# A change to a kernel

A Trainium2 kernel in Tile. Each change is traced through the code before it is run; then its result is given, and at the end why.

## The inputs

From the reference program:

~~~python
D_MODEL = 1024
BATCH = 1
SEQ = 4096
DEPTH = 1
N_META = 16
LRU_WIDTH = 1024
LRU_HEADS = 8
LRU_BLOCK = LRU_WIDTH // LRU_HEADS
CONV_WIDTH = 4
LRU_C = 8.0
RET_HEADS = 8
RET_QK_DIM = 64
RET_V_DIM = 128
RET_QK_WIDTH = RET_HEADS * RET_QK_DIM
RET_WIDTH = RET_HEADS * RET_V_DIM
CHUNK = 128
ROPE_BASE = 10000.0
MIX_WIDTH = LRU_WIDTH + RET_WIDTH
SPLIT_SIZES = (LRU_WIDTH, LRU_WIDTH, RET_QK_WIDTH, RET_QK_WIDTH, RET_WIDTH, RET_WIDTH)
IN_WIDTH = sum(SPLIT_SIZES)
EPS = 1e-6
kernel_name = 'hymba_style_rglru_retention_hybrid'
_first_inputs = setup_inputs
_narrow_inputs = setup_inputs
~~~

The reference program's inputs, by name, type and shape:

~~~text
x: float32 [1, 4096, 1024]
meta_tokens: float32 [16, 1024]
norm_gain: float32 [1, 1024]
w_in: float32 [1, 1024, 5120]
conv_w: float32 [1, 4, 1024]
conv_b: float32 [1, 1024]
w_rg: float32 [1, 8, 128, 128]
b_rg: float32 [1, 1024]
w_ig: float32 [1, 8, 128, 128]
b_ig: float32 [1, 1024]
lru_lambda: float32 [1, 1024]
ret_norm_gain: float32 [1, 1024]
w_out: float32 [1, 2048, 1024]
final_norm_gain: float32 [1024]
~~~

## The kernel

This version passes the check below.

~~~python
import math
from contextlib import ExitStack
import numpy as np
import concourse.bass as bass
import concourse.tile as tile
from concourse import mybir
from concourse._compat import with_exitstack
F32 = mybir.dt.float32
F32R = mybir.dt.float32r
AF = mybir.ActivationFunctionType
ALU = mybir.AluOpType
PSUM = bass.MemoryType.PSUM
DRAM = bass.MemoryType.DRAM
P = 128
D = 1024
KT = D // P
SEQ = 4096
NM = 16
NT = SEQ // P
HEADS = 8
QK = 64
VD = 128
EPS = 1e-6
LW = 1024
TB = 512
NBIG = 28
@with_exitstack
def hybrid_kernel(ctx: ExitStack, tc: tile.TileContext, xa, xt, x, meta, w_in, w_out,
                  w_rg, w_ig, vecs, fgain, trig, trigm, mask, dec, ident, out):
    nc = tc.nc
    store = nc.sync
    cpool = ctx.enter_context(tc.tile_pool(name="const", bufs=1))
    big = ctx.enter_context(tc.tile_pool(name="big", bufs=NBIG))
    raws = ctx.enter_context(tc.tile_pool(name="raws", bufs=6))
    dpool = ctx.enter_context(tc.tile_pool(name="dpool", bufs=1, space=DRAM))
    psp = ctx.enter_context(tc.tile_pool(name="psp", bufs=2, space=PSUM))
    acd = ctx.enter_context(ExitStack())
    mp = acd.enter_context(tc.tile_pool(name="mp", bufs=2))
    ydram = [dpool.tile([P, 16, P], F32, name=f"ydram{n}") for n in range(NT)]
    def const(shape, name, src=None, dtype=F32):
        t = cpool.tile(shape, dtype, name=name)
        if src is not None:
            nc.sync.dma_start(out=t, in_=src)
        return t
    vec = const([P, 10, 8], "vec", vecs)
    gain = vec[:, 0, :]
    pm_half = const([P, 8], "pm_half")
    nc.vector.memset(pm_half, -0.5)
    rstd = const([P, NT + 1], "rstd")
    ssum = const([P, NT + 1], "ssum")
    state = const([P, 2, VD], "state")
    es = const([P, NT, 2], "es")
    er = const([P, NT], "er")
    carry = const([P, 4], "carry")
    hist = const([P, 4, 3], "hist")
    hb = const([P, 2, 8], "hb")
    wsc = const([P, 16], "wsc")
    c4 = const([P, 8], "c4")
    cm2 = const([P, 8], "cm2")
    def rsqrt_mean(dst, src, np_, cols, scale):
        nc.gpsimd.tensor_scalar(dst, src, scale, EPS, op0=ALU.mult, op1=ALU.add)
        nc.gpsimd.tensor_tensor(dst, dst, pm_half[:np_, :cols], op=ALU.pow)
    def channel_constants():
        nc.vector.tensor_scalar(hb, vec[:, 2:4, :], 0.5, None, op0=ALU.mult)
        nc.vector.memset(wsc[:, 0:8], 0.5)
        nc.vector.tensor_scalar(wsc[:, 8:16], vec[:, 5, :], 0.5, None, op0=ALU.mult)
        lam = vec[:, 4, :]
        tmp = {}
        for nm in ("ee", "nabs", "z", "zp", "w", "w2", "acc", "ml", "sp"):
            tmp[nm] = const([P, 8], "lam_" + nm)
        ee, nabs, z, zp, w, w2, acc, ml, sp = tmp.values()
        nc.vector.memset(ee, math.e)
        nc.scalar.activation(nabs, lam, AF.Abs)
        nc.vector.tensor_scalar(nabs, nabs, -1.0, None, op0=ALU.mult)
        nc.gpsimd.tensor_tensor(z, ee, nabs, op=ALU.pow)
        nc.vector.tensor_scalar(zp, z, 2.0, None, op0=ALU.add)
        nc.vector.reciprocal(zp, zp)
        nc.vector.tensor_tensor(w, z, zp, op=ALU.mult)
        nc.vector.tensor_tensor(w2, w, w, op=ALU.mult)
        nc.vector.memset(acc, 1.0 / 19.0)
        for n in range(17, 0, -2):
            nc.vector.tensor_tensor(acc, acc, w2, op=ALU.mult)
            nc.vector.tensor_scalar(acc, acc, 1.0 / n, None, op0=ALU.add)
        nc.vector.tensor_tensor(acc, acc, w, op=ALU.mult)
        nc.vector.tensor_scalar(ml, lam, -1.0, 0.0, op0=ALU.mult, op1=ALU.max)
        nc.vector.scalar_tensor_tensor(sp, acc, 2.0, ml, op0=ALU.mult, op1=ALU.add)
        nc.vector.tensor_scalar(c4, sp, 2.0, None, op0=ALU.mult)
        nc.vector.tensor_scalar(cm2, sp, -4.0, None, op0=ALU.mult)
    def split(src, hi, lo, scale=None):
        if scale is None:
            nc.scalar.activation(hi, src, AF.Identity)
            nc.vector.tensor_tensor(lo, src, hi.bitcast(F32), op=ALU.subtract)
        else:
            nc.scalar.activation(hi, src, AF.Identity, scale=scale)
            nc.vector.scalar_tensor_tensor(lo, src, scale, hi.bitcast(F32),
                                           op0=ALU.mult, op1=ALU.subtract)
    def mm3(ps, a, b, start, stop):
        (ah, al), (bh, bl) = a, b
        nc.tensor.matmul(ps, ah, bh, start=start, stop=False)
        nc.tensor.matmul(ps, ah, bl, start=False, stop=False)
        nc.tensor.matmul(ps, al, bh, start=False, stop=stop)
    w_lru = w_in.rearrange("(k p) c -> p k c", p=P)
    idf = None
    def lru_weight(ph, b, kind, fast):
        c0 = kind * LW + (4 * ph + b) * P
        raw = raws.tile([P, KT, P], F32, tag="raw", name="lraw")
        nc.sync.dma_start(out=raw, in_=w_lru[:, :, c0:c0 + P])
        hi = big.tile([P, KT, P], F32R, tag="b", name="lwh")
        lo = big.tile([P, KT, P], F32R, tag="b", name="lwl")
        if fast:
            for k in range(KT):
                split(raw[:, k], hi[:, k], lo[:, k], scale=gain[:, k:k + 1])
        else:
            nc.gpsimd.tensor_tensor(raw, raw, gain.unsqueeze(2).to_broadcast([P, KT, P]), op=ALU.mult)
            split(raw, hi, lo)
        return hi, lo
    def gate_weight(ph):
        raw = raws.tile([P, 2, 4, P], F32, tag="raw", name="graw")
        nc.sync.dma_start(out=raw[:, 0], in_=w_rg[4 * ph:4 * ph + 4].rearrange("h i j -> i h j"))
        nc.sync.dma_start(out=raw[:, 1], in_=w_ig[4 * ph:4 * ph + 4].rearrange("h i j -> i h j"))
        hi = big.tile([P, 2, 4, P], F32R, tag="b", name="gwh")
        lo = big.tile([P, 2, 4, P], F32R, tag="b", name="gwl")
        split(raw, hi, lo)
        return hi, lo
    rws, rxs = {}, {}
    def ret_w(ph, kind, k2):
        if (ph, kind, k2) not in rws:
            raw = raws.tile([P, 2, 512], F32, tag="raw", name="cwraw")
            if kind == 0:
                for s in range(2):
                    c0 = 2048 + 512 * s + 256 * ph
                    nc.sync.dma_start(out=raw[:, :, s * 256:(s + 1) * 256],
                                      in_=w_lru[:, 2 * k2:2 * k2 + 2, c0:c0 + 256])
            else:
                c0 = 2048 + 1024 * kind + 512 * ph
                nc.sync.dma_start(out=raw, in_=w_lru[:, 2 * k2:2 * k2 + 2, c0:c0 + 512])
            hi = big.tile([P, 2, 512], F32R, tag="b", name="cwh")
            lo = big.tile([P, 2, 512], F32R, tag="b", name="cwl")
            for k in range(2):
                split(raw[:, k], hi[:, k], lo[:, k], scale=gain[:, 2 * k2 + k:2 * k2 + k + 1])
            rws[ph, kind, k2] = (hi, lo)
        return rws[ph, kind, k2]
    def ret_x(ph, n):
        if (ph, n) not in rxs:
            if n < 0:
                raw = raws.tile([P, KT, NM], F32, tag="raw", name="mraw")
                nc.sync.dma_start(out=raw, in_=xa[:, :, 0:NM])
                xm = big.tile([P, KT, P], F32R, tag="b", name="xm")
                nc.gpsimd.memset(xm.bitcast(F32), 0.0)
                split(raw, xm[:, :, 0:NM], xm[:, :, 32:32 + NM])
                rxs[ph, n] = xm
            else:
                raw = raws.tile([P, KT, P], F32, tag="raw", name="xraw")
                nc.sync.dma_start(out=raw, in_=xt[n])
                hi = big.tile([P, KT, P], F32R, tag="b", name="xhi")
                lo = big.tile([P, KT, P], F32R, tag="b", name="xlo")
                nc.scalar.activation(hi, raw, AF.Identity)
                nc.gpsimd.tensor_tensor(lo, raw, hi.bitcast(F32), op=ALU.subtract)
                rxs[ph, n] = (hi, lo)
        return rxs[ph, n]
    wst = [[[dpool.tile([P, 2, 512], F32, name=f"wst{h}_{i}_{g}") for g in range(2)] for i in range(8)]
           for h in range(2)]
    hdram = [dpool.tile([P, D], F32, name=f"hdram{n}") for n in range(NT)]
    def stage_w(h, k):
        r = []
        for kk in (k, k + 4):
            t = raws.tile([P, 2, 512], F32, tag="raw", name="sraw")
            r0 = (8 * h + kk) * P
            nc.sync.dma_start(out=t, in_=w_out[r0:r0 + P, :].rearrange("p (c d) -> p c d", c=2))
            nc.gpsimd.tensor_scalar(t, t, wsc[:, 8 * h + kk:8 * h + kk + 1], None, op0=ALU.mult)
            r.append(t)
        (b11, b12), (b21, b22) = [(t[:, 0], t[:, 1]) for t in r]
        def put(i, src):
            store.dma_start(out=wst[h][i][k // 2][:, k % 2, :], in_=src)
        put(1, b11)
        put(2, b21)
        put(3, b22)
        nc.gpsimd.tensor_tensor(b11, b12, b11, op=ALU.subtract)
        put(5, b11)
        nc.gpsimd.tensor_tensor(b12, b22, b12, op=ALU.subtract)
        put(7, b12)
        nc.gpsimd.tensor_tensor(b22, b22, b11, op=ALU.subtract)
        put(6, b22)
        nc.gpsimd.tensor_tensor(b21, b21, b22, op=ALU.subtract)
        put(4, b21)
    wo = {}
    xwp = osp = gb = None
    chain = []
    def load(out_, in_):
        with ExitStack() as st:
            if chain:
                st.enter_context(tc.issue_after(chain.pop().ins))
            chain.append(nc.sync.dma_start(out=out_, in_=in_))
    ORDER = ((1, 0), (6, 1), (7, 2), (5, 3), (2, 0), (4, 2), (3, 3))
    def out_w(h, i, g):
        if (h, i, g) not in wo:
            raw = raws.tile([P, 2, 512], F32, tag="raw", name="oraw")
            load(raw, wst[h][i][g])
            pool = xwp if i in (3, 4) or (i, g) == (2, 1) else big
            hi = pool.tile([P, 2, 512], F32R, tag="b", name="owh")
            lo = pool.tile([P, 2, 512], F32R, tag="b", name="owl")
            split(raw, hi, lo)
            wo[h, i, g] = (hi, lo)
        return wo[h, i, g]
    class Unit:
        def __init__(self, h, n0, n1):
            self.h, self.n, self.y, self.raw = h, (n0, n1), {}, None
        def load(self):
            self.raw = []
            for n in self.n:
                t = raws.tile([P, 2, 4, P], F32, tag="raw", name="yraw")
                load(t, ydram[n][:, 8 * self.h:8 * self.h + 8, :].rearrange("p (g k) t -> p g k t", g=2))
                self.raw.append(t)
        def operand(self, i):
            if self.raw is None:
                self.load()
            (a11, a12), (a21, a22) = [(t[:, 0], t[:, 1]) for t in self.raw]
            if i == 6:
                self.s1 = osp.tile([P, 4, P], F32, name="s1")
                nc.vector.tensor_tensor(self.s1, a21, a22, op=ALU.add)
                nc.vector.tensor_tensor(a21, a11, a21, op=ALU.subtract)
                nc.vector.tensor_tensor(a11, self.s1, a11, op=ALU.subtract)
            elif i == 3:
                nc.vector.tensor_tensor(a12, a12, a11, op=ALU.subtract)
            src = {1: a11, 6: a11, 7: a21, 5: getattr(self, "s1", None), 2: a12, 4: a22, 3: a12}[i]
            t = big.tile([P, 2, 4, P], F32R, tag="b", name="yop")
            split(src, t[:, 0], t[:, 1])
            self.y[i] = t
    def residual(u):
        u.r = []
        for n in u.n:
            t = raws.tile([P, D], F32, tag="raw", name="xres")
            load(t, hdram[n])
            u.r.append(t)
    def late_unit(u):
        return u.h == 1 and u.n[1] == NT - 1
    def product(u, i, b):
        if i == 1:
            u.g = [psp.tile([P, 512], F32, tag=t, name=f"o{t}") for t in "abcd"]
        if i == 7:
            u.x = [osp.tile([P, D], F32, name=f"h{j}") for j in range(2)]
            if late_unit(u):
                residual(u)
        yt, ps = u.y[i], u.g[b]
        more = i in (2, 3, 4)
        for k in range(4):
            hi, lo = out_w(u.h, i, k // 2)
            ah, al = yt[:, 0, k, :], yt[:, 1, k, :]
            bh, bl = hi[:, k % 2], lo[:, k % 2]
            nc.tensor.matmul(ps, ah, bh, start=k == 0 and not more, stop=False, skip_group_check=more)
            nc.tensor.matmul(ps, ah, bl, start=False, stop=False, skip_group_check=more)
            mm = nc.tensor.matmul(ps, al, bh, start=False, stop=k == 3, skip_group_check=more)
        return mm
    def combine(u, i):
        g = u.g
        if i == 1:
            u.u = osp.tile([P, 512], F32, name="u2")
            nc.scalar.copy(out=u.u, in_=g[0])
            return
        if i == 6:
            return nc.vector.tensor_tensor(u.u, u.u, g[1], op=ALU.add)
        x0, x1 = u.x
        if i == 7:
            return nc.vector.tensor_tensor(x1[:, 512:], u.u, g[2], op=ALU.add)
        add = lambda o, p, q: nc.vector.tensor_tensor(o, p, q, op=ALU.add)
        if i == 5:
            return add(x1[:, 512:], x1[:, 512:], g[3])
        if late_unit(u):
            r0, r1 = u.r
            if i == 2:
                add(r0[:, 512:], r0[:, 512:], u.u)
                add(r1[:, :512], r1[:, :512], u.u)
                add(x1[:, 512:], r1[:, 512:], x1[:, 512:])
                return add(x0[:, :512], r0[:, :512], g[0])
            if i == 4:
                op = add(x1[:, :512], r1[:, :512], g[2])
                finished(u, 1, g[2])
            else:
                op = add(x0[:, 512:], r0[:, 512:], g[3])
                finished(u, 0, g[3])
            return op
        if i == 2:
            return nc.scalar.copy(out=x0[:, :512], in_=g[0])
        if i == 4:
            op = add(x1[:, :512], u.u, g[2])
            finished(u, 1, g[2])
        else:
            op = add(x0[:, 512:], u.u, g[3])
            finished(u, 0, g[3])
        return op
    ending = []
    def finished(u, j, sq):
        t, n = u.x[j], u.n[j]
        if u.h == 0:
            nc.gpsimd.dma_start(out=hdram[n], in_=t, accum_op=ALU.add)
            return
        if not late_unit(u):
            nc.gpsimd.dma_start(out=t, in_=hdram[n], accum_op=ALU.add)
        for c in range(2):
            nc.scalar.activation(sq, t[:, 512 * c:512 * c + 512], AF.Square, accum_out=es[:, n, c:c + 1])
        nc.gpsimd.tensor_scalar(er[:, n:n + 1], es[:, n, 0:1], es[:, n, 1:2], D * EPS,
                                op0=ALU.add, op1=ALU.add)
        nc.gpsimd.tensor_tensor(er[:, n:n + 1], er[:, n:n + 1], pm_half[:, 0:1], op=ALU.pow)
        ending.append((t, n))
    def end(keep=0):
        while len(ending) > keep:
            t, n = ending.pop(0)
            nc.vector.scalar_tensor_tensor(t, t, er[:, n:n + 1], gb, op0=ALU.mult, op1=ALU.mult)
            nc.gpsimd.dma_start(out=out[n * P:(n + 1) * P, :], in_=t)
    steps = []
    for h in range(2):
        for grp in [(0, 2)] + [(2 * v,) for v in range(2, 16)]:
            us = [Unit(h, n, n + 1) for n in grp]
            steps += [(u, i, b) for i, b in ORDER for u in us]
    def sweep():
        ready = 0
        for s, (u, i, b) in enumerate(steps):
            while ready < (2 if s < 2 else min(len(steps), s + 10)):
                v, j, _ = steps[ready]
                if j not in v.y:
                    v.operand(j)
                ready += 1
            if s == 2:
                for j, _ in ORDER:
                    for g in range(2):
                        out_w(0, j, g)
            mm = product(u, i, b)
            if s == 1:
                yield mm
                combine(steps[0][0], 1)
            if s:
                op = combine(u, i)
            if i == 5 or (i, u.n[0]) == (6, 4):
                with tc.issue_after(op.ins):
                    end(2 if i == 6 else 0)
            if u.h == 0 and u.n[1] == NT - 1:
                for g in range(2):
                    out_w(1, i, g)
        end()
    bounds = [0, NM + 2 * P] + [NM + 4 * P + TB * i for i in range(8)]
    ttiles = []
    for i in range(len(bounds) - 1):
        lo_, hi_ = bounds[i], bounds[i + 1]
        ttiles.append((lo_, hi_ - lo_, list(range(max(0, (lo_ - NM) // P), (hi_ - NM) // P))))
    rrow = [dpool.tile([1, TB], F32, name=f"rrow{i}") for i in range(len(ttiles))]
    with ExitStack() as ab:
        tp = ab.enter_context(tc.tile_pool(name="ab_t", bufs=1))
        def stats_tile(n):
            xn = raws.tile([P, D], F32, tag="raw", name="xn")
            if n < 0:
                nc.sync.dma_start(out=xn[:NM], in_=meta)
                nc.scalar.activation(xn[:NM], xn[:NM], AF.Square, accum_out=ssum[:NM, NT:NT + 1])
                rsqrt_mean(rstd[:NM, NT:NT + 1], ssum[:NM, NT:NT + 1], NM, 1, 1.0 / D)
                nc.gpsimd.tensor_copy(out=rstd[32:32 + NM, NT:NT + 1], in_=rstd[:NM, NT:NT + 1])
            else:
                nc.sync.dma_start(out=xn, in_=x[n * P:(n + 1) * P, :])
                nc.scalar.activation(xn, xn, AF.Square, accum_out=ssum[:, n:n + 1])
                rsqrt_mean(rstd[:, n:n + 1], ssum[:, n:n + 1], P, 1, 1.0 / D)
        def stats(i):
            t0, T, tiles = ttiles[i]
            if i == 0:
                stats_tile(-1)
            for n in tiles:
                stats_tile(n)
            if i > 0:
                store.dma_start(out=rrow[i][0, :T].rearrange("(n p) -> p n", p=P),
                                in_=rstd[:, tiles[0]:tiles[-1] + 1])
        def load_rb(ph, i):
            t0, T, tiles = ttiles[i]
            rb = mp.tile([P, TB], F32, tag="rb", name="rb", bufs=2)
            if ph == 0 and i == 0:
                pr = psp.tile([P, TB], F32, tag="c", name="pr")
                nc.tensor.matmul(pr[:, 0:NM], rstd[:NM, NT:NT + 1].to_broadcast([NM, P]), idf[:NM, :NM],
                                 start=True, stop=True)
                for j, n in enumerate(tiles):
                    nc.tensor.matmul(pr[:, NM + j * P:NM + (j + 1) * P],
                                     rstd[:, n:n + 1].to_broadcast([P, P]), idf, start=True, stop=True)
                nc.vector.tensor_copy(out=rb[:, :T], in_=pr[:, :T])
                store.dma_start(out=rrow[i][:, :T], in_=rb[0:1, :T])
            else:
                nc.sync.dma_start(out=rb[:, :T],
                                  in_=rrow[i][:, :T].partition_broadcast(P).rearrange("a b c -> a (b c)"))
            return rb
        def load_x(i, k2):
            t0, T, tiles = ttiles[i]
            raw = raws.tile([P, 2, TB], F32, tag="raw", name="xraw")
            nc.sync.dma_start(out=raw[:, :, :T], in_=xa[:, 2 * k2:2 * k2 + 2, t0:t0 + T])
            hi = big.tile([P, 2, TB], F32R, tag="b", name="xhi")
            lo = big.tile([P, 2, TB], F32R, tag="b", name="xlo")
            if i == 0 and k2 >= 2:
                nc.scalar.activation(hi[:, :, :T], raw[:, :, :T], AF.Identity)
                nc.gpsimd.tensor_tensor(lo[:, :, :T], raw[:, :, :T], hi[:, :, :T].bitcast(F32), op=ALU.subtract)
            else:
                split(raw[:, :, :T], hi[:, :, :T], lo[:, :, :T])
            return hi, lo
        def proj(ps, wt, parts, T):
            whi, wlo = wt
            for k in range(KT):
                hi, lo = parts[k // 2]
                mm3(ps[:, :T], (whi[:, k, :], wlo[:, k, :]), (hi[:, k % 2, :T], lo[:, k % 2, :T]),
                    k == 0, k == KT - 1)
        def block_front(ph, i, b, px, rb, T):
            ch = 4 * ph + b
            xl = mp.tile([P, 3 + TB], F32, tag="xlb", name="xlb", bufs=2)
            if i == 0:
                nc.vector.memset(xl[:, 0:3], 0.0)
            else:
                nc.vector.tensor_copy(out=xl[:, 0:3], in_=hist[:, b, :])
            nc.vector.tensor_tensor(xl[:, 3:3 + T], px[:, :T], rb[:, :T], op=ALU.mult)
            nc.vector.tensor_copy(out=hist[:, b, :], in_=xl[:, T:T + 3])
            xc = mp.tile([P, TB], F32, tag="xc", name="xc", bufs=2)
            head = nc.scalar.activation(xc[:, :T], xl[:, 3:3 + T], AF.Identity,
                                 bias=vec[:, 1, ch:ch + 1], scale=vec[:, 9, ch:ch + 1])
            for j in range(3):
                conv = nc.vector.scalar_tensor_tensor(xc[:, :T], xl[:, j:j + T], vec[:, 6 + j, ch:ch + 1],
                                               xc[:, :T], op0=ALU.mult, op1=ALU.add)
            xch = mp.tile([P, TB], F32R, tag="xch", name="xch", bufs=2)
            xcl = mp.tile([P, TB], F32R, tag="xcl", name="xcl", bufs=2)
            split(xc[:, :T], xch[:, :T], xcl[:, :T])
            return xc, xch, xcl, conv, head
        def block_back(ph, gw, st, T):
            b, xc, xch, xcl, pg, rb = st
            ch = 4 * ph + b
            ps = []
            for g in range(2):
                pgt = psp.tile([P, TB], F32, tag="cd"[g], name="pgt")
                mm3(pgt[:, :T], (gw[0][:, g, b, :], gw[1][:, g, b, :]), (xch[:, :T], xcl[:, :T]), True, True)
                ps.append(pgt)
            sg = tp.tile([P, TB], F32, tag="sg", name="sg", bufs=5)
            tg = mp.tile([P, TB], F32, tag="tg", name="tg", bufs=1)
            nc.vector.tensor_tensor(sg[:, :T], pg[:, :T], rb[:, :T], op=ALU.mult)
            nc.scalar.activation(tg[:, :T], sg[:, :T], AF.Tanh, scale=0.5)
            nc.vector.scalar_tensor_tensor(sg[:, :T], tg[:, :T], 1.0, sg[:, :T], op0=ALU.add, op1=ALU.mult)
            a = tp.tile([P, TB], F32, tag="a", name="a", bufs=4)
            t = tp.tile([P, TB], F32, tag="t", name="t", bufs=4)
            m = tp.tile([P, TB], F32, tag="m", name="m", bufs=4)
            nc.scalar.activation(a[:, :T], ps[0][:, :T], AF.Tanh, bias=hb[:, 0, ch:ch + 1], scale=0.5)
            nc.scalar.activation(m[:, :T], ps[1][:, :T], AF.Tanh, bias=hb[:, 1, ch:ch + 1], scale=0.5)
            nc.scalar.activation(t[:, :T], a[:, :T], AF.Tanh, bias=c4[:, ch:ch + 1], scale=c4[:, ch:ch + 1])
            ex = nc.scalar.activation(a[:, :T], a[:, :T], AF.Exp, bias=cm2[:, ch:ch + 1], scale=cm2[:, ch:ch + 1])
            nc.vector.scalar_tensor_tensor(m[:, :T], m[:, :T], 1.0, xc[:, :T], op0=ALU.add, op1=ALU.mult)
            return b, a, t, m, sg, ex
        def tail_roots(backs, T):
            with tc.issue_after(backs[-1][-1].ins):
                for b, a, t, m, sg, ex in backs:
                    nc.scalar.activation(t[:, :T], t[:, :T], AF.Sqrt, scale=0.25)
        def tail(ph, i, back, T, tiles):
            b, a, t, m, sg, ex = back
            ch = 4 * ph + b
            nc.vector.scalar_tensor_tensor(t[:, :T], a[:, :T], 1.0, t[:, :T], op0=ALU.add, op1=ALU.mult)
            nc.vector.tensor_tensor(m[:, :T], m[:, :T], t[:, :T], op=ALU.mult)
            nc.vector.tensor_tensor_scan(t[:, :T], a[:, :T], m[:, :T],
                                         0.0 if i == 0 else carry[:, b:b + 1],
                                         op0=ALU.mult, op1=ALU.add)
            nc.vector.tensor_copy(out=carry[:, b:b + 1], in_=t[:, T - 1:T])
            nc.vector.tensor_tensor(sg[:, :T], sg[:, :T], t[:, :T], op=ALU.mult)
            o = NM if i == 0 else 0
            for j, n in enumerate(tiles):
                store.dma_start(out=ydram[n][:, ch, :], in_=sg[:, o + j * P:o + (j + 1) * P])
        lw, gws, xparts = {}, {}, {}
        def get_w(ph, b, kind, fast=False):
            if (ph, b, kind) not in lw:
                lw[ph, b, kind] = lru_weight(ph, b, kind, fast)
            return lw[ph, b, kind]
        def get_x(ph, i, k2):
            if (ph, i, k2) not in xparts:
                xparts[ph, i, k2] = load_x(i, k2)
            return xparts[ph, i, k2]
        def get_g(ph):
            if ph not in gws:
                gws[ph] = gate_weight(ph)
            return gws[ph]
        last = len(ttiles) - 1
        prev = None
        backs, tails = [], []
        def finish(prev, conv=None):
            nonlocal backs, tails
            ph, gw, st, Tp, pi_, ptiles = prev
            backs.append(block_back(ph, gw, st, Tp))
            if len(backs) == 4:
                tail_roots(backs, Tp)
                tails = [(ph, pi_, bk, Tp, ptiles) for bk in backs]
                backs = []
            if tails and conv is not None:
                with tc.issue_after(conv.ins):
                    tail(*tails.pop(0))
        for ph in range(2):
            for i, (t0, T, tiles) in enumerate(ttiles):
                if ph == 0 and i == 0:
                    get_x(0, 0, 0)
                    get_w(0, 0, 0, True)
                parts = [get_x(ph, i, k2) for k2 in range(4)]
                if ph == 0 and i == 0:
                    get_w(0, 0, 1, True)
                    idf = const([P, P], "idf", ident)
                    get_w(0, 1, 0)
                    get_w(0, 1, 1)
                    stats(0)
                rb = None
                for b in range(4):
                    px = psp.tile([P, TB], F32, tag="a", name="px")
                    proj(px, get_w(ph, b, 0), parts, T)
                    pg = psp.tile([P, TB], F32, tag="b", name="pg")
                    proj(pg, get_w(ph, b, 1), parts, T)
                    if rb is None:
                        rb = load_rb(ph, i)
                        gw = get_g(ph)
                        if ph == 0 and i == 0:
                            channel_constants()
                    xc, xch, xcl, conv, head = block_front(ph, i, b, px, rb, T)
                    if prev is not None:
                        finish(prev, conv)
                    if b == (1 if i else 2) and ph == 0 and i < last:
                        with tc.issue_after(head.ins):
                            stats(i + 1)
                    if i == last:
                        if ph == 0:
                            if b == 0:
                                get_w(1, 0, 0)
                                get_w(1, 0, 1)
                            elif b == 1:
                                for k2 in range(3):
                                    get_x(1, 0, k2)
                            elif b == 2:
                                get_x(1, 0, 3)
                                get_g(1)
                        else:
                            if b == 0:
                                for k2 in range(3):
                                    ret_w(0, 0, k2)
                            elif b == 1:
                                ret_w(0, 0, 3)
                                ret_x(0, -1)
                            elif b == 2:
                                ret_x(0, 0)
                                ret_w(0, 1, 0)
                    prev = (ph, gw, (b, xc, xch, xcl, pg, rb), T, i, tiles)
                    if ph == 1 and i < 8 and b == 2:
                        stage_w(i // 4, i % 4)
                        for n in range(4 * i, 4 * i + 4):
                            store.dma_start(out=hdram[n], in_=x[n * P:(n + 1) * P, :])
            if ph == 0:
                get_w(1, 1, 0)
                get_w(1, 1, 1)
            else:
                for k2 in range(1, 4):
                    ret_w(0, 1, k2)
        finish(prev)
        while tails:
            tail(*tails.pop(0))
    with ExitStack() as cd:
        tp = cd.enter_context(tc.tile_pool(name="cd_t", bufs=2, reuse_waits="tile"))
        kp = cd.enter_context(tc.tile_pool(name="cd_c", bufs=2, reuse_waits="tile"))
        pads = []
        for nm in ("qbh", "qbl", "sbh", "sbl"):
            t = kp.tile([P, 2, 2, P], F32R, name=nm, bufs=1)
            nc.gpsimd.memset(t.bitcast(F32), 0.0)
            pads.append(t)
        qbh, qbl, sbh, sbl = pads
        def transpose4(dst, src):
            sv = src.rearrange("p (a g e) -> p a g e", a=4, g=4)
            for g in range(4):
                for q in range(4):
                    ins = nc.vector.transpose(dst[32 * g:32 * g + 32, :, 32 * q:32 * q + 32],
                                              sv[32 * q:32 * q + 32, :, g, :])
            return ins
        def state_parts():
            for j in range(2):
                r = slice(64 * j, 64 * j + 64)
                nc.scalar.copy(out=sbh[r, :, j, :], in_=state[r])
                nc.vector.tensor_tensor(sbl[r, :, j, :], state[r], sbh[r, :, j, :].bitcast(F32), op=ALU.subtract)
        late = []
        for ph in range(2):
            wts = {}
            def weights(kind):
                return [ret_w(ph, kind, k2) for k2 in range(4)]
            def proj(kind, xs):
                wt = weights(kind)
                ps = psp.tile([P, 512], F32, tag="abb"[kind], name=f"ps{kind}")
                xh, xl = xs
                for k in range(KT):
                    hi, lo = wt[k // 2]
                    mm3(ps, (xh[:, k, :], xl[:, k, :]), (hi[:, k % 2], lo[:, k % 2]), k == 0, k == KT - 1)
                return ps
            def proj_meta(kind, xm, c0):
                wt = weights(kind)
                ps = psp.tile([P, 512], F32, tag="ab"[kind], name=f"psm{kind}")
                for k in range(KT):
                    for s in range(2):
                        nc.tensor.matmul(ps[:, c0:], xm[:, k, :], wt[k // 2][s][:, k % 2, c0:],
                                         start=(k == 0 and s == 0), stop=(k == KT - 1 and s == 1))
                rm, rm32 = rstd[:NM, NT:NT + 1], rstd[32:32 + NM, NT:NT + 1]
                t = mp.tile([NM, 512], F32, tag="mm", name="mt", bufs=4)
                nc.scalar.activation(t[:, c0:], ps[32:32 + NM, c0:], AF.Identity, scale=rm32)
                r = mp.tile([NM, 512], F32, tag="mm", name="mr", bufs=4)
                nc.vector.scalar_tensor_tensor(r[:, c0:], ps[:NM, c0:], rm, t[:, c0:], op0=ALU.mult, op1=ALU.add)
                return r
            def rope(src, tg, rows, h0, h1, col, dcols):
                nh = h1 - h0
                pv = src[:rows, h0 * QK:h1 * QK].rearrange("p (h d) -> p h d", d=QK)
                m1 = mp.tile([P, 8, QK], F32, tag="tg", name="m1", bufs=1)
                m2 = mp.tile([P, 8, QK], F32, tag="xc", name="m2")
                rd = mp.tile([P, 8, QK], F32, tag="rb", name="rd")
                if col is None:
                    sc = dcols
                else:
                    sc = mp.tile([P, 8], F32, tag="sc", name="sc")
                    nc.gpsimd.tensor_scalar(sc, dcols, rstd[:, col:col + 1], None, op0=ALU.mult)
                nc.vector.tensor_tensor(m1[:rows, h0:h1], pv, tg[:rows, 0:64].unsqueeze(1).to_broadcast([rows, nh, QK]),
                                        op=ALU.mult)
                for s in range(2):
                    nc.vector.tensor_tensor(
                        m2[:rows, h0:h1, 32 * s:32 * s + 32], pv[:, :, 32 - 32 * s:64 - 32 * s],
                        tg[:rows, 64 + 32 * s:96 + 32 * s].unsqueeze(1).to_broadcast([rows, nh, 32]), op=ALU.mult)
                nc.vector.tensor_tensor(m1[:rows, h0:h1], m1[:rows, h0:h1], m2[:rows, h0:h1], op=ALU.add)
                nc.vector.tensor_tensor(rd[:rows, h0:h1], m1[:rows, h0:h1],
                                        sc.unsqueeze(2).to_broadcast([rows, nh, QK]), op=ALU.mult)
                return rd
            def front_qk(n):
                cur = {"n": n, "xs": ret_x(ph, n)}
                tg = mp.tile([P, 128], F32, tag="trig", name="tg")
                nc.sync.dma_start(out=tg, in_=trig[n])
                pqk = proj(0, cur["xs"])
                rd = rope(pqk, tg, P, 0, 8, n, dc[:, 0, :])
                kn = tp.tile([P, 2, 256], F32R, tag="kn", name="kn")
                split(rd[:, 4:8].rearrange("p h d -> p (h d)"), kn[:, 0], kn[:, 1])
                cur["rd"], cur["kn"] = rd, kn
                return cur
            def front_v(cur):
                n = cur["n"]
                pv_ = proj(1, cur["xs"])
                v = mp.tile([P, 512], F32, tag="xc", name="v")
                nc.scalar.activation(v, pv_, AF.Identity, scale=rstd[:, n:n + 1])
                cur["v"] = v
                if n < NT - 1:
                    vh = mp.tile([P, 512], F32R, tag="xch", name="vh")
                    vl = mp.tile([P, 512], F32R, tag="xcl", name="vl")
                    split(v, vh, vl)
                    cur["vs"] = (vh, vl)
            def front_g(cur):
                n = cur["n"]
                pg = proj(2, cur["xs"])
                gs = tp.tile([P, 512], F32, tag="gs", name="gs")
                th = tp.tile([P, 512], F32, tag="th", name="th", bufs=1)
                hr = tp.tile([P, 1], F32, tag="hr", name="hr")
                nc.gpsimd.tensor_scalar(hr, rstd[:, n:n + 1], 0.5, None, op0=ALU.mult)
                nc.scalar.activation(th, pg, AF.Tanh, scale=hr)
                nc.scalar.activation(gs, pg, AF.Identity, scale=rstd[:, n:n + 1])
                nc.vector.scalar_tensor_tensor(gs, th, 1.0, gs, op0=ALU.add, op1=ALU.mult)
                cur["gs"] = gs
                pT = tp.tile([P, 4, P], F32, tag="pT", name="pT", bufs=1)
                cur["tr"] = transpose4(pT, cur["rd"].rearrange("p h d -> p (h d)"))
                qh = tp.tile([P, 4, P], F32R, tag="qh", name="qh")
                ql = tp.tile([P, 4, P], F32R, tag="ql", name="ql")
                split(pT, qh, ql)
                for j in range(2):
                    r = slice(64 * j, 64 * j + 64)
                    nc.scalar.copy(out=qbh[r, :, j, :], in_=pT[r, 0:2, :])
                    nc.scalar.copy(out=qbl[r, :, j, :], in_=ql[r, 0:2, :].bitcast(F32))
                cur["q"] = (qh, ql)
            def back_s(st):
                qh, ql = st["q"]
                pS = psp.tile([P, 4, P], F32, tag="c", name="pS")
                for p2 in range(2):
                    mm3(pS[:, 2 * p2:2 * p2 + 2, :], (qh[:, 2 + p2, :], ql[:, 2 + p2, :]),
                        (qbh[:, p2], qbl[:, p2]), True, True)
                sm = tp.tile([P, 4, P], F32, tag="sm", name="sm")
                nc.vector.tensor_tensor(sm, pS, msk.rearrange("p (h c) -> p h c", c=P), op=ALU.mult)
                st["sm"] = sm
            def back_o(st):
                n, sm, v, kn = st["n"], st["sm"], st["v"], st["kn"]
                qh, ql = st["q"]
                po = psp.tile([P, 4, VD], F32, tag="d", name="po")
                for p2 in range(2):
                    mm3(po[:, 2 * p2:2 * p2 + 2, :], (qh[:, p2, :], ql[:, p2, :]), (sbh[:, p2], sbl[:, p2]),
                        True, False)
                    for j in range(2):
                        h = 2 * p2 + j
                        nc.tensor.matmul(po[:, h, :], sm[:, h, :], v[:, h * VD:(h + 1) * VD],
                                         start=False, stop=(j == 1))
                if n < NT - 1:
                    vh, vl = st["vs"]
                    pkv = psp.tile([P, 2, 2, VD], F32, tag="d", name="pkv")
                    for p2 in range(2):
                        c = slice(p2 * 128, p2 * 128 + 128)
                        c2 = slice(p2 * 256, p2 * 256 + 256)
                        mm3(pkv[:, p2], (kn[:, 0, c], kn[:, 1, c]), (vh[:, c2], vl[:, c2]), True, True)
                    for p2 in range(2):
                        for j in range(2):
                            r = slice(64 * j, 64 * j + 64)
                            nc.vector.scalar_tensor_tensor(state[r, p2, :], state[r, p2, :], dc[r, 2, p2:p2 + 1],
                                                           pkv[r, p2, j, :], op0=ALU.mult, op1=ALU.add)
                    state_parts()
                mv = tp.tile([P, 4, 2], F32, tag="mv", name="mv")
                bs = tp.tile([P, 4, 6], F32, tag="bs", name="bs")
                for h in range(4):
                    nc.vector.bn_stats(bs[:, h, :], po[:, h, :])
                    nc.vector.bn_aggr(mv[:, h, :], bs[:, h, :])
                rs = tp.tile([P, 4], F32, tag="rs", name="rs")
                rsqrt_mean(rs, mv[:, :, 1], P, 4, 1.0)
                nb = tp.tile([P, 4], F32, tag="nb", name="nb")
                nc.gpsimd.tensor_tensor(nb, mv[:, :, 0], rs, op=ALU.mult)
                nc.gpsimd.tensor_scalar(nb, nb, -1.0, None, op0=ALU.mult)
                on = mp.tile([P, 4, VD], F32, tag="xlb", name="on")
                for h in range(4):
                    nc.scalar.activation(on[:, h, :], po[:, h, :], AF.Identity, bias=nb[:, h:h + 1],
                                         scale=rs[:, h:h + 1])
                st["on"] = on
            def back_g(st):
                on = st["on"]
                nc.vector.tensor_tensor(on, on, st["gs"].rearrange("p (h d) -> p h d", d=VD), op=ALU.mult)
            def back_y(st, ph=ph):
                n, on = st["n"], st["on"]
                yt = mp.tile([P, 4, P], F32, tag="mm", name="yt", bufs=4)
                py = psp.tile([P, 4, P], F32, tag="c", name="py")
                for h in range(4):
                    nc.tensor.transpose(py[:, h, :], on[:, h, :], idf)
                nc.scalar.copy(out=yt, in_=py)
                store.dma_start(out=ydram[n][:, 8 + 4 * ph:12 + 4 * ph, :], in_=yt)
            msk = kp.tile([P, 4 * P], F32, tag="msk", name="msk", bufs=1)
            dc = mp.tile([P, 3, 8], F32, tag="dc", name="dc")
            tgm = mp.tile([P, 128], F32, tag="trig", name="tgm")
            weights(0)
            xm = ret_x(ph, -1)
            nc.sync.dma_start(out=tgm[:NM], in_=trigm)
            nc.sync.dma_start(out=dc, in_=dec[ph])
            nc.sync.dma_start(out=msk, in_=mask[ph])
            mk = proj_meta(0, xm, 256)
            cur = front_qk(0)
            rdm = rope(mk, tgm, NM, 4, 8, None, dc[:NM, 1, 4:8])
            mv_ = proj_meta(1, xm, 0)
            vm = mv_
            front_v(cur)
            pkv = psp.tile([P, 2, 2, VD], F32, tag="d", name="pkvm")
            for h in range(4):
                p2, j = divmod(h, 2)
                nc.tensor.matmul(pkv[64 * j:64 * j + 64, p2, j, :], rdm[:NM, 4 + h, :], vm[:, h * VD:(h + 1) * VD],
                                 start=True, stop=True)
            for j in range(2):
                r = slice(64 * j, 64 * j + 64)
                nc.scalar.copy(out=state[r], in_=pkv[r, :, j, :])
            state_parts()
            front_g(cur)
            with tc.issue_after(cur["tr"].ins):
                for st, bg, by in late:
                    bg(st)
                    by(st)
            prev, prev2 = cur, None
            for n in range(1, NT + 1):
                cur = front_qk(n) if n < NT else None
                if n == NT - 1:
                    if ph == 0:
                        for k2 in range(4):
                            ret_w(1, 0, k2)
                    else:
                        for g in range(2):
                            out_w(0, 1, g)
                back_s(prev)
                if cur is not None:
                    front_v(cur)
                if n == NT - 1:
                    if ph == 0:
                        ret_x(1, -1)
                        for k2 in range(4):
                            ret_w(1, 1, k2)
                    else:
                        for g in range(2):
                            out_w(0, 6, g)
                if cur is not None:
                    front_g(cur)
                if n == NT - 1:
                    if ph == 0:
                        ret_x(1, 0)
                    else:
                        for g in range(2):
                            out_w(0, 7, g)
                back_o(prev)
                if ph == 0 and n == NT:
                    late = [(prev2, back_g, back_y), (prev, back_g, back_y)]
                elif prev2 is not None:
                    with tc.issue_after((cur or prev)["tr"].ins):
                        back_g(prev2)
                        back_y(prev2)
                prev, prev2 = cur, prev
            if ph == 1:
                sw = sweep()
                mark = next(sw)
                back_g(prev2)
                with tc.issue_after(mark.ins):
                    back_y(prev2)
    acd.close()
    with ExitStack() as ee_:
        xwp = ee_.enter_context(tc.tile_pool(name="e_w", bufs=10, reuse_waits="tile"))
        osp = ee_.enter_context(tc.tile_pool(name="e_s", bufs=2, reuse_waits="tile"))
        gb = osp.tile([P, D], F32, name="gb", bufs=1)
        nc.sync.dma_start(out=gb, in_=fgain.partition_broadcast(P).rearrange("a b c -> a (b c)"))
        nc.vector.tensor_scalar(gb, gb, math.sqrt(D), None, op0=ALU.mult)
        for _ in sw:
            pass
def _tables():
    f = np.float32
    half = QK // 2
    inv = (10000.0 ** (-np.arange(half, dtype=np.float64) / half)).astype(f)
    ang = (np.arange(NM + SEQ, dtype=f)[:, None] * inv[None, :]).astype(f).astype(np.float64)
    cos, sin = np.cos(ang), np.sin(ang)
    tab = np.concatenate([cos, cos, -sin, sin], axis=1).astype(f)
    trigm = tab[:NM]
    trig = tab[NM:].reshape(NT, P, 128)
    lg = np.log1p(-np.exp2(-5.0 - np.arange(HEADS, dtype=np.float64)))
    idx = np.arange(P, dtype=np.float64)
    mask = np.zeros((2, P, 4, P))
    dec = np.zeros((2, P, 3, 8))
    for h in range(HEADS):
        ph, j = divmod(h, 4)
        ok = idx[None, :] >= idx[:, None]
        mask[ph, :, j, :] = np.where(ok, np.exp(-P * lg[h]), 0.0)
        dec[ph, :, 0, j] = np.exp((idx + 1.0) * lg[h])
        dec[ph, :, 0, 4 + j] = np.exp((P - 1.0 - idx) * lg[h]) * QK ** -0.5
        dec[ph, :NM, 1, 4 + j] = np.exp((NM - 1.0 - idx[:NM]) * lg[h]) * QK ** -0.5
    for ph in range(2):
        for p2 in range(2):
            for j in range(2):
                dec[ph, 64 * j:64 * j + 64, 2, p2] = np.exp(P * lg[4 * ph + 2 * p2 + j])
    return trig, trigm, mask.reshape(2, P, 4 * P).astype(f), dec.astype(f)
def kernel(**inputs):
    import concourse.bacc as _bacc
    from concourse.bass_utils import run_bass_kernel_spmd as _run
    i = {k: np.asarray(v) for k, v in inputs.items()}
    x = i["x"][0]
    col = lambda v: v.reshape(8, P).T
    trig, trigm, mask, dec = _tables()
    vecs = np.stack([col(i["norm_gain"][0]), col(i["conv_b"][0]), col(i["b_rg"][0]), col(i["b_ig"][0]),
                     col(i["lru_lambda"][0]), col(i["ret_norm_gain"][0])]
                    + [col(i["conv_w"][0, j]) for j in range(4)], axis=1)
    arrays = {
        "xa": np.concatenate([i["meta_tokens"], x]).reshape(NM + SEQ, KT, P).transpose(2, 1, 0),
        "xt": x.reshape(NT, P, KT, P).transpose(0, 3, 2, 1),
        "x": x,
        "meta": i["meta_tokens"],
        "w_in": i["w_in"][0],
        "w_out": i["w_out"][0],
        "w_rg": i["w_rg"][0],
        "w_ig": i["w_ig"][0],
        "vecs": vecs,
        "fgain": i["final_norm_gain"].reshape(1, D),
        "trig": trig,
        "trigm": trigm,
        "mask": mask,
        "dec": dec,
        "ident": np.eye(P, dtype=np.float32),
    }
    nc = _bacc.Bacc("TRN2", target_bir_lowering=False, num_devices=1)
    feed, args = {}, []
    for name, a in arrays.items():
        a = np.ascontiguousarray(a)
        feed[f"in_{name}_dram"] = a
        args.append(nc.dram_tensor(f"in_{name}_dram", a.shape, mybir.dt.from_np(a.dtype),
                                   kind="ExternalInput").ap())
    args.append(nc.dram_tensor("out_0_dram", (SEQ, D), F32, kind="ExternalOutput").ap())
    with tile.TileContext(nc, schedule_with_timeline_sim=True) as tc:
        hybrid_kernel(tc, *args)
    r = _run(nc, [feed], core_ids=[0])
    return r.results[0]["out_0_dram"].reshape(1, SEQ, D)
~~~

## The check

Each version is built for the chip and then run in the instruction-level simulator with its race detector on. The run must end, and the outputs must be finite and agree with the reference within bounds. A version can fail by a data race, a semaphore race, a deadlock, NaN or inf, wrong values, a read of memory that it has not written, or a refusal by the build. The simulator fills memory that was never written with NaN and refuses most reads of bytes that still belong to an earlier tile. Tile gives a tile its slot at its first write; tiles of one tag take their slots in the order in which the code first writes them, while other ready work may be reordered; a deadlock over slots is found when the kernel is built.

## Change 1, to the kernel above

~~~diff
--- before.py
+++ after.py
@@ -216,7 +216,7 @@
                 self.load()
             (a11, a12), (a21, a22) = [(t[:, 0], t[:, 1]) for t in self.raw]
             if i == 6:
-                self.s1 = osp.tile([P, 4, P], F32, name="s1")
+                self.s1 = raws.tile([P, 4, P], F32, tag="raw", name="s1")
                 nc.vector.tensor_tensor(self.s1, a21, a22, op=ALU.add)
                 nc.vector.tensor_tensor(a21, a11, a21, op=ALU.subtract)
                 nc.vector.tensor_tensor(a11, self.s1, a11, op=ALU.subtract)
@@ -315,20 +315,21 @@
     def sweep():
         ready = 0
         for s, (u, i, b) in enumerate(steps):
-            while ready < (2 if s < 2 else min(len(steps), s + 10)):
+            while ready < (4 if s < 4 else 10 if s == 4 else min(len(steps), s + 10)):
                 v, j, _ = steps[ready]
                 if j not in v.y:
                     v.operand(j)
                 ready += 1
-            if s == 2:
+            if s == 4:
                 for j, _ in ORDER:
                     for g in range(2):
                         out_w(0, j, g)
             mm = product(u, i, b)
-            if s == 1:
+            if s == 3:
                 yield mm
-                combine(steps[0][0], 1)
-            if s:
+                for v, j, _ in steps[:3]:
+                    combine(v, j)
+            if s >= 3:
                 op = combine(u, i)
             if i == 5 or (i, u.n[0]) == (6, 4):
                 with tc.issue_after(op.ins):
~~~

### Trace

**Step 1. Hunks.**
- Hunk 1: `s1`, `[P, 4, P]` F32, 2048 B per partition, moves from `osp` (own tag, 2 slots) to `raws`, tag `raw`. That tag has 6 slots, shared with `yraw`, `oraw` and `xres`.
- Hunk 2a: the look-ahead bound becomes 4 for s < 4, 10 at s == 4, and s + 10 after that.
- Hunk 2b: the bulk `out_w(0, j, g)` moves from s == 2 to s == 4.
- Hunk 2c: the yield moves from s == 1 to s == 3, `combine` of steps 0..2 runs after it, and `op` is set from s = 3 on. This touches PSUM tags `a` and `b` (`u.g[0]`, `u.g[1]`).

**Step 2. Names at the first `next(sw)`.** `osp` and `xwp` are still `None` there. Steps 0..3 are (u0,1), (u2,1), (u0,6), (u2,6). `operand(6)` now takes `s1` from `raws`. `product` touches `osp` only at `i == 7`, which is s = 4. `out_w(0,1,g)` and `out_w(0,6,g)` were already made at `n == NT - 1`, so `xwp` is not reached. `combine` uses `osp` only after the yield, once `osp = ee_.enter_context(...)` has run. The names are sound.

**Step 3. PSUM at the start.** Do four products before the yield take banks that `back_y` needs? They write g[0] (tag `a`) and g[1] (tag `b`) of u0 and u2, two slots each. Earlier holders were the projections, read by `front_qk`, `front_v` and `front_g` of chunk 31. `py` uses tag `c`, whose g[2] is first written at s = 4, behind `py`. The transposes follow `mark`, which depends on loads of `ydram[2]` and `ydram[3]`, not on `ydram[31]`. No cycle.

**Step 4. Combine order.** After the yield come combine(u0,1), combine(u2,1), combine(u0,6), then `op = combine(u, i)` for (u2,6). `u.u` is written from g[0] before g[1] is added, in each unit. Product 2 accumulates into g[0] later, and the tracked read-before-write dependency holds it behind the copy. `op` is first needed at `i == 5`, s = 6 or later. The values are unchanged.

**Step 5. `raws` at the start.** Two units load 2 `yraw` each (4 slots), then two `s1` (2 slots): 6 of 6. At s = 4 the loop makes operands 4..9: i = 7, 7, 5, 5, 2, 2. The i = 5 operands are the last readers of `s1`, so both slots come free before the eight `oraw` in code order. The tag `b` count is 12 weight tiles, plus 10 `yop`, plus 6 more weight tiles (5/0, 5/1, 2/0), which is 28 of 28 with no release needed. `xwp` takes 10 of 10. The start closes: the weight loads were placed after operand 5.

**Step 6. Middle trip, one unit per group.** A unit holds 2 `yraw` and 1 `s1`. All its operands precede the next unit's load in code, and no `oraw` comes between. At s = 50 at most 3 slots are pinned by one unit and the rest serve the next load. This closes.

**Step 7. The h = 0 to h = 1 change.** Indices: the first group takes 14 steps, and 14 single units take 7 each. Unit n = (30,31) of h = 0 is therefore steps 105..111, and h = 1 starts at 112. `for grp in [(0, 2)] + ...` interleaves two units again: 112 (u0',1), 113 (u2',1), 114 (u0',6), 115 (u2',6), 116 and 117 i = 7, 118 and 119 i = 5, 120 and 121 i = 2, 122 and 123 i = 4, 124 and 125 i = 3. With the bound s + 10, operand k is made at s = k - 9:
- s = 103: u0' loads, 2 slots.
- s = 104: u2' loads, 2 slots, 4 held.
- s = 105: `s1` of u0', 5 held. The product (u30,1) follows, then `out_w(1,1,0)` and `out_w(1,1,1)`, since `u.h == 0 and u.n[1] == NT - 1` is true. Each `oraw` passes through the sixth slot and leaves after its split.
- s = 106: `s1` of u2' takes the sixth slot, 6 of 6. The product (u30,6) follows, then `out_w(1,6,0)` wants a seventh.

**Step 8. Can any of the six be released for `oraw(1,6,0)`?** The four `yraw` are read until the i = 3 operands, steps 124 and 125, made at s = 115 and 116. `s1` of u0' is last read by `split(src, t[:, 0], t[:, 1])` of step 118, made at s = 109, and `s1` of u2' by step 119 at s = 110. Those are later in code, but a later reader alone could be scheduled earlier, so the destination decides. It is `t = big.tile([P, 2, 4, P], F32R, tag="b", name="yop")`.

`out_w(1,6,0)` also takes its `owh` and `owl` from `big`, because i = 6 is neither 3 nor 4 nor (2,1). Their default-path tag is explicitly `"b"`. In code they come at s = 106, ahead of the `yop` of 118 at s = 109. Tiles of one tag are first written in code order, so the `yop` of step 118 cannot be written before `owh(1,6,0)`.

**Step 9. The cycle.** `owh(1,6,0)` needs `oraw(1,6,0)` loaded. That load needs a `raw` slot. The earliest slot needs the last read of `s1` of u0', which writes `yop` 118. `yop` 118 must follow `owh(1,6,0)` in tag `b`. Free slots in `big` do not help, since the block is the order and not the count. With `s1` in `osp`, only four `raw` slots were pinned here and two served the weight loads.

**Step 10. Remaining places.** `residual` adds 2 `xres` for the last unit, beside 3 slots of that unit at most, with no unit after it. `s1` fits in a 4096 B slot, so space does not grow. `tensor_tensor` on VectorE with SBUF operands starting at partition 0 stays legal. `reuse_waits` is not needed for `raws`, because it stays open throughout.

**Step 11. Weighing.** Start, PSUM use and values hold. The hand-over at s = 106 pins all six `raw` slots and demands a seventh, whose release lies behind it in tag `b`. This does not depend on timing, so the build's slot allocation should find the circular wait before any simulation. The forecast is a deadlock.

Verdict before the run: it deadlocks (chance of passing: 4 in 100).

### Result

The version deadlocked.

~~~text
DeadlockException: Deadlock detected!
Tile oraw_23150 (needed by I-23151, InstDMACopy from kernel.py::193) is waiting for a slot of tag 'raw' of pool 'raws' (bufs=6); all of that tag's slots are held by s1_23093, s1_23130, yraw_23051, yraw_23053, yraw_23072, yraw_23074.
If the tiles on a line above must be live at the same time, raise bufs= for their tag or give some of them another tag.
  line 861, in kernel: with tile.TileContext(nc, schedule_with_timeline_sim=True) as tc:
~~~

## Trying a fix

Step 9 found this cycle: `oraw_23150`, the load for `out_w(1,6,0)`, wants a seventh `raw` slot; `s1_23093`, `s1_23130` and the four `yraw` tiles hold all six. Only `s1` tiles made before `osp` exists need `raws`; later ones must stay out.

~~~diff
--- before.py
+++ after.py
@@ -217,5 +217,8 @@
             (a11, a12), (a21, a22) = [(t[:, 0], t[:, 1]) for t in self.raw]
             if i == 6:
-                self.s1 = raws.tile([P, 4, P], F32, tag="raw", name="s1")
+                if osp is None:
+                    self.s1 = raws.tile([P, 4, P], F32, tag="raw", name="s1")
+                else:
+                    self.s1 = osp.tile([P, 4, P], F32, tag="s1", name="s1")
                 nc.vector.tensor_tensor(self.s1, a21, a22, op=ALU.add)
                 nc.vector.tensor_tensor(a21, a11, a21, op=ALU.subtract)
~~~

The two `s1` made before the yield stay in `raws`, so four products still precede it. Every later `s1` uses the two `osp` slots of the passing kernel, leaving two `raw` slots for weights at the hand-over. Space equals the passing kernel's. The remaining risk is a race or ordering fault in the opening, where four products, their PSUM reads and the last `back_y` meet, which the build failure could have hidden. Chance of passing: 88 in 100.

The patched version passed the check.

The pass confirms the cure: the start with two `s1` in `raws` and four products before the yield holds for build, values and races; it was not run on a chip. The patch gives up the move of `s1` for every later unit. "later ones must stay out" is too strong: the finding bars two `s1` at the hand-over, and the build of change 1 gave the later single units of h = 0 their `raw` slots before it stopped, though no run checked their values or races.

## Why change 1 failed

By the stated rule, tiles of one tag are first written in code order, so `owh` of `out_w(1, 6, 0)` cannot wait, through its `oraw`, for a `raw` slot whose last reader writes a later tile of tag `b`. Before the change, `self.s1 = osp.tile([P, 4, P], F32, name="s1")` kept both scratch tiles out of `raws`, so at the hand-over the four `yraw` left two slots for the weight loads.

On a chip. The build stops while the instructions are being ordered, so no program exists and nothing reaches a chip.

The trace in hindsight. The forecast was right, and by the true cause. Steps 7 to 9 decided it.

Step 8 is partly false: "The four `yraw` are read until the i = 3 operands". That holds for the first tile of each unit (`a11`, `a12`). The second (`a21`, `a22`) is last read for `i == 4`, steps 122 and 123, made at s = 113 and 114. Both are still behind the `s1` release at s = 109, so the finding stands.

Step 3 is incomplete where it names chunk 31 alone. Tag `a` has two slots, held last by `front_qk` of chunks 30 and 31. Its `front_v` and `front_g` of chunk 31 are right for tag `b`.

The deadlock left the values and races of steps 3 to 5 untested. The patched version keeps that opening and passed, which bears out their findings.

To carry over. When a scratch tile moves into a shared tag, count that tag's live tiles where two interleaved units overlap another user of the tag, not only at the start. Then check whether the reader that would release a slot writes a second tag behind the waiting user's own tile.
